# A change to a kernel

A Trainium2 kernel in Tile. Each change is traced through the code before it is run; then its result is given, and at the end why.

## The inputs

From the reference program:

~~~python
D_MODEL = 1024
BATCH = 1
SEQ = 1024
DEPTH = 2
N_EVEN = (DEPTH + 1) // 2
N_ODD = DEPTH // 2
ALPHA = (2.0 * DEPTH) ** 0.25
BETA = (8.0 * DEPTH) ** -0.25
LN_EPS = 1e-5
CONV_DIM = D_MODEL // 2
CONV_WIDTH = 31
SGU_DIM = D_MODEL // 2
SGU_GROUPS = 4
SGU_GROUP_DIM = SGU_DIM // SGU_GROUPS
CHUNK = 128
AB_IN = 2 * CONV_DIM + 2 * SGU_DIM
AB_MIX = CONV_DIM + SGU_DIM
RWKV_HEAD = 64
RWKV_HEADS = D_MODEL // RWKV_HEAD
DECAY_LORA = 64
AAA_LORA = 64
GATE_LORA = 128
GN_EPS = 64e-5
FFN_HIDDEN = -(-8 * D_MODEL // (3 * 256)) * 256
kernel_name = 'hybrid_conv_sgu_rwkv7_deepnorm'
~~~

The reference program's inputs, by name, type and shape:

~~~text
x: float32 [1, 1024, 1024]
ab_w_in: float32 [1, 1024, 2048]
ab_b_in: float32 [1, 2048]
conv_w: float32 [1, 31, 1, 512]
conv_b: float32 [1, 512]
conv_norm_g: float32 [1, 512]
conv_norm_b: float32 [1, 512]
sgu_norm_g: float32 [1, 512]
sgu_norm_b: float32 [1, 512]
sgu_w: float32 [1, 4, 128, 128]
sgu_b: float32 [1, 4, 128]
ab_w_out: float32 [1, 1024, 1024]
ab_b_out: float32 [1, 1024]
rwkv_mu: float32 [1, 6, 1024]
rwkv_w_rkv: float32 [1, 3, 1024, 1024]
rwkv_w0: float32 [1, 1024]
rwkv_w_w1: float32 [1, 1024, 64]
rwkv_w_w2: float32 [1, 64, 1024]
rwkv_a0: float32 [1, 1024]
rwkv_a_w1: float32 [1, 1024, 64]
rwkv_a_w2: float32 [1, 64, 1024]
rwkv_g_w1: float32 [1, 1024, 128]
rwkv_g_w2: float32 [1, 128, 1024]
rwkv_k_k: float32 [1, 1024]
rwkv_k_a: float32 [1, 1024]
rwkv_r_k: float32 [1, 16, 64]
rwkv_ln_g: float32 [1, 1024]
rwkv_ln_b: float32 [1, 1024]
rwkv_w_out: float32 [1, 1024, 1024]
ffn_w_in: float32 [2, 1024, 5632]
ffn_w_out: float32 [2, 2816, 1024]
ln_mix_g: float32 [2, 1024]
ln_mix_b: float32 [2, 1024]
ln_ffn_g: float32 [2, 1024]
ln_ffn_b: float32 [2, 1024]
~~~

## The kernel

This version passes the check below. Parts that the changes do not touch are left out, as marked.

~~~python
from contextlib import ExitStack
import itertools
import math
import concourse.bass as bass
import concourse.tile as tile
from concourse import mybir
from concourse.masks import make_identity
F32 = mybir.dt.float32
F32R = mybir.dt.float32r
F16 = mybir.dt.float16
U8 = mybir.dt.uint8
U32 = mybir.dt.uint32
AF = mybir.ActivationFunctionType
ALU = mybir.AluOpType
PSUM = bass.MemoryType.PSUM
DRAM = bass.MemoryType.DRAM
P = 128
D = 1024
T = 1024
KT = 8
TH = 512
HID = 2816
NHT = HID // P
TAPS = 31
ALPHA = 4.0 ** 0.25
LN_EPS = 1e-5
GN_EPS = 64e-5
CDEC = math.exp(-0.5)
NH = 16
COLS = [("b_in", 12), ("conv_w", 2 * TAPS), ("conv_wp", 2 * 32), ("conv_b", 4), ("cn_g", 4), ("cn_b", 4),
        ("mu", 48), ("w0", 8), ("a0", 8), ("k_k", 8), ("k_a", 8), ("r_k", 8),
        ("mix0_g", 8), ("mix0_b", 8), ("ffn0_g", 8), ("ffn0_b", 8), ("mix1_g", 8), ("mix1_b", 8)]
COFF = {}
_o = 0
for _n, _c in COLS:
    COFF[_n] = _o
    _o += _c
NCOLS = _o
ROWS = ["ab_b_out", "mix0_g", "mix0_b", "ffn0_g", "ffn0_b", "mix1_g", "mix1_b", "ffn1_g", "ffn1_b",
        "rln_g", "rln_b"]
HROWS = ["b_v", "sn_g", "sn_b", "sgu_b"]
class Ctx:
    pass
def f(ap):
    return ap.bitcast(F32)
SLOT = 1056
N_ARENA, N_W, N_RAW, N_T = 34, 9, 3, 8
NB_A, NB_B, NB_C = 3, 3, 2
FIRST = 7
LN_A = {3: (0,), 4: (1,), 5: (2,), 6: (3,)}
JP = 4
KEEP = 6
BANKS = "bbbaaacc"
HP = 4
CH = 64
AHEAD = 4
INV = 1
ORDER = "ICIPCEIPDICPIECDICPICICPDICI"
SCAN_EARLY = 32
E_EARLY, E_LOAD, E_TURN, E_PER, E_LN = 2, (175, 153, 140, 29), 33, 1, 1
CONV_DVE = (0, 1)
CONV_PE = (2, 3)
CONV_B = 1
PUMP = dict(dve=5)
TB = 8
def build(tc, xT, xtok, w_ab, w_abv, w_abo, cols, rows, hrows, sguw, f_in, f_out, w_r, w_k, w_v, w_o,
          l_w1, l_a1, l_g1, l_w2, l_a2, l_g2, out, dbg=None):
    nc = tc.nc
    c = Ctx()
    c.tc, c.nc = tc, nc
    c.first_loads = None
    with ExitStack() as es:
        setup(c, es, rows, hrows)
        dram = es.enter_context(tc.tile_pool(name="dram", bufs=1, space=DRAM))
        xres = dram.tile([T, D], F32, name="xres")
        scr = {n: dram.tile([8, P, 8, P], F32, name=f"scr_{n}") for n in ("R", "K", "KN", "KA", "SW")}
        scrv = dram.tile([T, D], F32, name="scr_v")
        scry = dram.tile([T, D], F32, name="scr_y")
        def show(n, tiles):
            if dbg is not None and n in dbg:
                for i, a in enumerate(tiles):
                    nc.sync.dma_start(dbg[n][i * P:(i + 1) * P, :], a)
        res = [dram.tile([T, D], F32, name=f"res{i}") for i in range(2)]
        hscr = dram.tile([NHT, P, T], F32, name="scr_h")
        xc = phase_a(c, xT, xtok, w_ab, w_abv, w_abo, sguw, cols, res[0])
        def masks():
            c.scan = scan_const(c)
        x1 = ffn(c, 0, xc, f_in, f_out, "mix0", "ffn0", res[0], hscr, fp32_out=True, spill=xres, aside=masks)
        if dbg is not None and "b" in dbg:
            nc.sync.dma_start(dbg["b"], xres)
        scan = phase_d(c, scr, scrv, scry, l_g2)
        phase_c(c, x1, scr, scrv, w_r, w_k, w_v, l_w1, l_a1, l_g1, l_w2, l_a2, scan)
        if dbg is not None and "R" in dbg:
            for n in scr:
                nc.sync.dma_start(dbg[n], scr[n])
            nc.sync.dma_start(dbg["V"], scrv)
        xc = phase_e(c, scry, xres, w_o, scan, res[1])
        if dbg is not None and "Y" in dbg:
            nc.sync.dma_start(dbg["Y"], scry)
        ffn(c, 1, xc, f_in, f_out, "mix1", "ffn1", res[1], hscr, final=out)
def setup(c, es, rows, hrows):
    nc, tc = c.nc, c.tc
    const = es.enter_context(tc.tile_pool(name="const", bufs=1))
    c.pool = es.enter_context(tc.tile_pool(name="arena", bufs=1))
    c.psum = es.enter_context(tc.tile_pool(name="psum", bufs=1, space=PSUM))
    c.const = const
    colt = const.tile([P, NCOLS], F32, name="colt")
    c.colt = colt
    c.col = lambda n, i=0: colt[:, COFF[n] + i:COFF[n] + i + 1]
    c.colr = lambda n, i, k: colt[:, COFF[n] + i:COFF[n] + i + k]
    c.row = lambda n: rows[ROWS.index(n):ROWS.index(n) + 1, :]
    c.hrow = lambda n: hrows[HROWS.index(n):HROWS.index(n) + 1, :]
    c.ident = const.tile([P, P], F32, name="ident")
    make_identity(nc, c.ident)
    c.mhalf = const.tile([P, 64], F32, name="mhalf")
    nc.vector.memset(c.mhalf, -0.5)
def big(c, name, dtype=F32, cols=1024):
    t = c.pool.tile([P, SLOT * 4 // mybir.dt.size(dtype)], dtype, name=name, tag="big", bufs=N_ARENA)
    return t[:, 0:cols]
def tmp(c, name, dtype=F32):
    return c.pool.tile([P, 512], dtype, name=name, tag="t", bufs=N_T)
def small(c, shape, name, tag, bufs=4):
    return c.pool.tile(shape, F32, name=name, tag=tag, bufs=bufs)
def bank(c, which, name, shape=None, dtype=F32):
    return c.psum.tile(shape or [P, 512], dtype, name=name, tag="ps" + which,
                       bufs=dict(a=NB_A, b=NB_B, c=NB_C)[which])
def bcast_row(c, row_ap, n, name):
    t = c.pool.tile([P, 1024], F32, name=name, tag="row", bufs=2)
    c.nc.sync.dma_start(t[:, 0:n], row_ap[:, 0:n].to_broadcast([P, n]))
    return t
def raw_load(c, src, n=1024):
    raw = c.pool.tile([P, 1024], F32, name="wraw", tag="wraw", bufs=N_RAW)
    d = c.nc.sync.dma_start(raw[:, 0:n], src)
    if c.first_loads:
        after(c, d, c.first_loads)
    return raw
def load_unit(c, src, arena=False, lo_eng=None):
    nc = c.nc
    raw = raw_load(c, src)
    if arena:
        hi, lo = big(c, "whi", F32R), big(c, "wlo", F32R)
    else:
        hi = c.pool.tile([P, 1024], F32R, name="whi", tag="w", bufs=N_W)
        lo = c.pool.tile([P, 1024], F32R, name="wlo", tag="w", bufs=N_W)
    nc.scalar.copy(hi, raw)
    (lo_eng or nc.vector).tensor_tensor(lo, raw, f(hi), op=ALU.subtract)
    return hi, lo
def split(c, hi, lo, src, on_act=True, eng=None):
    nc = c.nc
    if on_act:
        nc.scalar.copy(hi, src)
    else:
        nc.vector.tensor_copy(hi, src)
    return (eng or nc.vector).tensor_tensor(lo, src, f(hi), op=ALU.subtract)
def pace(c, ins):
    return after(c, ins, c.last_mm)
def after(c, ins, dep):
    c.tc.add_manual_dep(ins.ins, dep.ins.name, mybir.DependencyInfo(
        mybir.DependencyClass.NoSync, mybir.DependencyReason.SCHED_ONLY), reason="pace")
    return ins
def act_half(c, name):
    r = []
    for q in range(4):
        hi = big(c, f"{name}h", F32R).rearrange("p (k t) -> p k t", k=2)
        lo = big(c, f"{name}l", F32R).rearrange("p (k t) -> p k t", k=2)
        r.append((hi, lo))
    return r
def mm3(c, ps, lhs, rhs, start, stop, ls, rs):
    nc = c.nc
    (ah, al), (bh, bl) = lhs, rhs
    nc.tensor.matmul(ps, ls(ah), rs(bh), start=start, stop=False)
    nc.tensor.matmul(ps, ls(ah), rs(bl), start=False, stop=False)
    c.last_mm = nc.tensor.matmul(ps, ls(al), rs(bh), start=False, stop=stop)
def proj_T(c, ps, unit, xs, m=P):
    for k in range(KT):
        mm3(c, ps, unit, xs[k // 2], k == 0, k == KT - 1, lambda w: w[:, k * m:(k + 1) * m],
            lambda a: a[:, k % 2, 0:TH])
def proj_tok(c, ps, units, xs, t, turn=None):
    for k in range(KT):
        mm3(c, ps, xs[k // 2], units[k // 2], k == 0, k == KT - 1, lambda a: a[:, k % 2, t * P:(t + 1) * P],
            lambda w: w[:, (k % 2) * 512:(k % 2) * 512 + 512])
        if turn:
            turn(k)
def norm_stats(c, n):
    return small(c, [P, n // 512, 6], "bst", f"bst{n // 512}")
def norm(c, dst, src, n, st=None, shift=False):
    nc = c.nc
    if st is None:
        st = norm_stats(c, n)
        for i in range(n // 512):
            nc.vector.bn_stats(st[:, i, :], src[:, i * 512:(i + 1) * 512])
    mv = small(c, [P, 2], "bmv", "bmv")
    nc.vector.bn_aggr(mv, st)
    ve = small(c, [P, 1], "ve", "ve")
    nc.vector.tensor_scalar_add(ve, mv[:, 1:2], LN_EPS)
    r = small(c, [P, 1], "rstd", "rstd")
    c.last_pow = nc.gpsimd.tensor_tensor(r, ve, c.mhalf[:, 0:1], op=ALU.pow)
    if dst is None and not shift:
        return mv[:, 0:1], r
    nb = small(c, [P, 1], "nb", "nb")
    nc.vector.scalar_tensor_tensor(nb, mv[:, 0:1], -1.0, r, op0=ALU.mult, op1=ALU.mult)
    if dst is None:
        return nb, r
    nc.scalar.activation(dst, src, AF.Identity, bias=nb, scale=r)
def ln_to_T(c, acc, tt, gname, dest, norms, fp32_out=False, st=None):
    nc = c.nc
    norm(c, acc, acc, D, st)
    nc.sync.dma_start(norms[tt * P:(tt + 1) * P, :], acc)
    h, col = tt // 4, (tt % 4) * P
    if not fp32_out:
        if tt % 2 == 0:
            for q in range(2):
                dest.x[q][tt // 2] = big(c, "xt").rearrange("p (u k t) -> p u k t", u=2, k=4)
    for q in range(2):
        pt = bank(c, "b", "pt", [P, 4, P])
        for j in range(4):
            nc.tensor.transpose(pt[:, j, :], acc[:, (q * 4 + j) * P:(q * 4 + j + 1) * P], c.ident)
        for j in range(4):
            k = q * 4 + j
            d = dest[h][k // 2][:, k % 2, 1 + col:1 + col + P] if fp32_out else dest.x[q][tt // 2][:, tt % 2, j, :]
            if j % 2 == 0:
                nc.vector.tensor_scalar(d, pt[:, j, :], c.col(gname + "_g", k), c.col(gname + "_b", k),
                                        op0=ALU.mult, op1=ALU.add)
            else:
                nc.scalar.activation(d, pt[:, j, :], AF.Identity, bias=c.col(gname + "_b", k),
                                     scale=c.col(gname + "_g", k))
        if not fp32_out and h == 0 and tt % 2:
            dest.put(c, ("11", "21")[q], tt // 2, dest.x[q][tt // 2])
class Seven:
    def __init__(self):
        self.x, self.B = [[None] * 4, [None] * 4], {}
    def put(self, c, name, u, src):
        if name not in self.B:
            self.B[name] = [tuple(big(c, "xc" + e, F32R).rearrange("p (k t) -> p k t", k=2) for e in "hl")
                            for _ in range(2)]
        s = slice(u % 2 * 256, u % 2 * 256 + 256)
        for e, (hi, lo) in enumerate(self.B[name]):
            v = lambda a: a[:, :, s].rearrange("p k (u t) -> p u k t", u=2)
            split(c, v(hi), v(lo), src[:, :, 2 * e:2 * e + 2, :])
    def combine(self, c):
        sub = lambda d, a, b: c.nc.vector.tensor_tensor(d, a, b, op=ALU.subtract)
        (x11, x12), (x21, x22) = [(x[0:2], x[2:4]) for x in self.x]
        for u in range(2):
            t2 = big(c, "t2").rearrange("p (u k t) -> p u k t", u=2, k=4)
            sub(x11[u], x12[u], x11[u])
            sub(t2, x22[u], x11[u])
            self.put(c, "t2", u, t2)
            sub(x21[u], x21[u], t2)
        for u in range(2):
            self.put(c, "t1", u, x11[u])
        for u in range(2):
            sub(x12[u], x22[u], x12[u])
            self.put(c, "t3", u, x12[u])
        for name, x in (("t4", x21), ("22", x22)):
            for u in range(2):
                self.put(c, name, u, x[u])
def ln_gain(c, x, rows):
    c.nc.gpsimd.tensor_tensor(x, x, rows[0], op=ALU.mult)
    c.nc.gpsimd.tensor_tensor(x, x, rows[1], op=ALU.add)
def ln_rows(c, name):
    return bcast_row(c, c.row(name + "_g"), D, "g_row"), bcast_row(c, c.row(name + "_b"), D, "b_row")
def phase_a(c, xT, xtok, w_ab, w_abv, w_abo, sguw, cols, res):
    nc = c.nc
    xs, loads = [], []
    def load_x(h, qs=range(4)):
        if len(xs) <= h:
            xs.append(act_half(c, "x"))
        for q in qs:
            raw = big(c, "xraw")
            loads.append(nc.sync.dma_start(raw, xT[h, :, q * 1024:(q + 1) * 1024]))
            if len(loads) > 1:
                after(c, loads[-1], loads[-2])
            split(c, xs[h][q][0], xs[h][q][1], raw.rearrange("p (k t) -> p k t", k=2))
    yin = [None] * 4
    consts = {}
    def load_consts():
        ca, cb, cc = big(c, "ca"), big(c, "cb"), big(c, "cc")
        for d, n in ((ca[:, 0:512], "b_v"), (ca[:, 512:], "sn_g"), (cb[:, 0:512], "sn_b"), (cb[:, 512:], "sgu_b")):
            nc.sync.dma_start(d, c.hrow(n).to_broadcast([P, 512]))
            consts[n] = d
        wsT = cc[:, 0:512].rearrange("p (g t) -> p g t", g=4)
        nc.sync.dma_start(wsT, sguw)
        nc.gpsimd.affine_select(wsT, wsT, pattern=[[0, 4], [1, P]], compare_op=ALU.is_ge, fill=0.0, base=0,
                                channel_multiplier=-1)
        consts["wsT"] = wsT
    acc = [None] * 8
    queue, co = {}, []
    def pump(n=None):
        for k, g in list(queue.items()):
            for _ in range(n or PUMP[k]):
                if next(g, "end") == "end":
                    del queue[k]
                    break
    ready = set()
    done = {(j, h): False for j in range(4) for h in range(2)}
    def drain(h):
        while not all(done[j, h] for j in range(4)):
            pump(1)
    def in_proj():
        for j in range(4):
            if j == 0:
# ... lines 302 to 304 left out
                load_x(0, [1, 2, 3])
                nc.sync.dma_start(c.colt, cols)
                load_x(1)
                c.first_loads = loads[FIRST]
            else:
                wv, wg = load_unit(c, w_ab[j]), load_unit(c, w_ab[4 + j])
            for h in range(2):
# ... lines 312 to 318 left out
                if j == h == 0:
                    co.extend([[big(c, "co").rearrange("p (k t) -> p k t", k=2) for _ in range(2)] for _ in range(2)])
                    queue.update(dve=conv_dve())
                    nc.vector.tensor_tensor(same, c.ident[:, 0:32], c.ident[:, 32:64], op=ALU.add)
                    nc.vector.tensor_tensor(same, same, c.ident[:, 64:96], op=ALU.add)
                    nc.vector.tensor_tensor(same, same, c.ident[:, 96:128], op=ALU.add)
                if h == 0:
                    yin[j] = big(c, "yin", cols=30 + T + 2)
                    nc.vector.memset(yin[j][:, 0:30], 0.0)
                    nc.vector.memset(yin[j][:, 30 + T:], 0.0)
# ... lines 329 to 336 left out
    same = c.const.tile([P, 32], F32, name="same")
    Y, Wd = {}, {}
    def shifted(j):
        Y[j] = [big(c, "ysh", cols=1052) for _ in range(4)]
        for g in range(4):
            for s_ in range(4):
                nc.sync.dma_start(Y[j][g][32 * s_:32 * s_ + 32, :], yin[j][32 * g:32 * g + 32, s_:s_ + 1052])
        w = small(c, [P, 32], "wtap", "wtap", 2)
        nc.vector.tensor_copy(w, c.colr("conv_wp", (j - 2) * 32, 32))
        nc.vector.memset(w[96:128, 28:32], 0.0)
        Wd[j] = c.pool.tile([P, 1024], F32, name="wdiag", tag="row", bufs=2)
        nc.vector.tensor_tensor(Wd[j].rearrange("p (b c) -> p b c", c=32), w.unsqueeze(2).to_broadcast([P, 32, 32]),
                                same.unsqueeze(1).to_broadcast([P, 32, 32]), op=ALU.mult)
    def conv_pe(j):
        for h in range(2):
            p = bank(c, "c", "pcv")
            for b in range(TB):
                for g in range(4):
                    c.last_mm = nc.tensor.matmul(
                        p[32 * g:32 * g + 32, :], Wd[j][:, b * P + 32 * g:b * P + 32 * g + 32],
                        Y[j][g][:, h * TH + 4 * b:h * TH + 4 * b + TH], start=b == 0, stop=b == TB - 1,
                        skip_group_check=True)
            nc.scalar.activation(co[h][j // 2][:, j % 2, :], p, AF.Identity, bias=c.col("conv_b", j))
            done[j, h] = True
    def u_proj(j):
        wu = first_u if j == 0 else load_unit(c, w_ab[8 + j])
        for h in range(2):
            pu = bank(c, "a", "pu")
# ... lines 365 to 372 left out
        if j % 2 == 1:
            for h in range(2):
                split(c, yz[h][2 + j // 2][0], yz[h][2 + j // 2][1], u[h][j // 2])
    def v_proj(tt, units, v):
        p = bank(c, "a", "pvv")
        proj_tok(c, p, units, xs[tt // 4], tt % 4)
        v[tt] = tmp(c, "v")
        nc.vector.tensor_tensor(v[tt], p, consts["b_v"], op=ALU.add)
        nc.scalar.activation(v[tt], v[tt], AF.Gelu_apprx_tanh)
        mean, r = norm(c, None, v[tt], 512)
        nc.vector.scalar_tensor_tensor(v[tt], v[tt], mean, consts["sn_g"], op0=ALU.subtract, op1=ALU.mult)
        nc.vector.scalar_tensor_tensor(v[tt], v[tt], r, consts["sn_b"], op0=ALU.mult, op1=ALU.add)
    def v_mix(tt, v):
        h, t = tt // 4, tt % 4
        p = bank(c, "c", "psv", [P, 4, P])
        for g in range(4):
            nc.tensor.matmul(p[:, g, :], v[tt][:, g * P:(g + 1) * P], consts["wsT"][:, g, :], start=True, stop=True)
        for e in range(2):
            nc.vector.tensor_tensor(u[h][e][:, :, t * P:(t + 1) * P], p[:, 2 * e:2 * e + 2, :],
                                    consts["sgu_b"].rearrange("p (g t) -> p g t", g=4)[:, 2 * e:2 * e + 2, :],
                                    op=ALU.add)
    def taps(j, h):
        return (co[h][j // 2][:, j % 2, :], lambda i: yin[j][:, h * TH + i:h * TH + i + TH],
                lambda i: c.col("conv_w", j * TAPS + i), c.col("conv_b", j))
    def conv_dve():
        for j, h in itertools.product(CONV_DVE, range(2)):
            while (j, h) not in ready:
                yield
            o, src, w, b = taps(j, h)
            pace(c, nc.vector.tensor_scalar(o, src(0), w(0), b, op0=ALU.mult, op1=ALU.add))
            for i in range(1, TAPS):
                yield
                pace(c, nc.vector.scalar_tensor_tensor(o, src(i), w(i), o, op0=ALU.mult, op1=ALU.add))
            done[j, h] = True
            yield
    def conv_norm(tt):
        h, t = tt // 4, tt % 4
        pt = bank(c, "b", "ct", [P, 4, P])
        for j in range(4):
            nc.tensor.transpose(pt[:, j, :], co[h][j // 2][:, j % 2, t * P:(t + 1) * P], c.ident)
        nb, r = norm(c, None, pt.rearrange("p j t -> p (j t)"), 512, shift=True)
        for e in range(2):
            nc.scalar.activation(co[h][e][:, :, t * P:(t + 1) * P], pt[:, 2 * e:2 * e + 2, :], AF.Identity, bias=nb,
                                 scale=r)
    def conv_act(tt):
        h, t = tt // 4, tt % 4
        p2 = bank(c, "b", "ct2", [P, 4, P])
        for j in range(4):
            nc.tensor.transpose(p2[:, j, :], co[h][j // 2][:, j % 2, t * P:(t + 1) * P], c.ident)
        ys = tmp(c, "ys").rearrange("p (j t) -> p j t", j=4)
        for j in range(4):
            nc.scalar.activation(ys[:, j, :], p2[:, j, :], AF.Silu, bias=c.col("cn_b", j), scale=c.col("cn_g", j))
        for e in range(2):
            hi, lo = yz[h][e]
            split(c, hi[:, :, t * P:(t + 1) * P], lo[:, :, t * P:(t + 1) * P], ys[:, 2 * e:2 * e + 2, :])
    xc = Seven()
    def ln(tt):
        ln_to_T(c, acc[tt], tt, "mix0", xc, res)
    in_proj()
    load_consts()
    units = [load_unit(c, w_abv[q]) for q in range(4)]
    u = [[big(c, "u").rearrange("p (k t) -> p k t", k=2) for _ in range(2)] for _ in range(2)]
    v = {}
    for tt in range(8):
# ... lines 437 to 455 left out
    for n in range(2):
        nc.sync.dma_start(bo[n], c.row("ab_b_out")[:, n * 512:(n + 1) * 512].to_broadcast([P, 512]))
    units = [load_unit(c, w_abo[q], arena=q >= 4) for q in range(8)]
    def out_proj(tt):
        h, t = tt // 4, tt % 4
        a = acc[tt] = big(c, "acc")
        raw = raw_load(c, xtok[tt * P:(tt + 1) * P, :])
        nc.scalar.activation(a, raw, AF.Copy, scale=ALPHA)
        for n in range(2):
            s = slice(n * 512, (n + 1) * 512)
            nc.gpsimd.tensor_tensor(a[:, s], a[:, s], bo[n], op=ALU.add)
        for n in range(2):
            s = slice(n * 512, (n + 1) * 512)
            p = bank(c, "a", "po")
            for q in range(8):
                mm3(c, p, yz[h][q // 2], units[q], q == 0, q == 7, lambda y: y[:, q % 2, t * P:(t + 1) * P],
                    lambda w: w[:, s])
            nc.vector.tensor_tensor(a[:, s], a[:, s], p, op=ALU.add)
    for tt in range(8):
        out_proj(tt)
        pump()
        if tt == CONV_B:
            drain(1)
            for t in range(4, 8):
                conv_norm(t)
        if tt == CONV_B + 1:
            for t in range(4, 8):
                conv_act(t)
        for t in LN_A.get(tt, ()):
            ln(t)
    for tt in range(4, 8):
        ln(tt)
    return xc
def ffn(c, layer, xc, f_in, f_out, before, lnname, res, hscr, fp32_out=False, final=None, spill=None, aside=None):
    nc = c.nc
    def block(src):
        t_ = c.pool.tile([P, 1024], F32R, name="wb", tag="w", bufs=N_W)
        hi, lo = t_[:, 0:512], t_[:, 512:1024]
        split(c, hi, lo, src)
        return hi, lo
    def prod(ps, w, name, start=False):
        for k in range(4):
            (ah, al), (bh, bl) = w, xc.B[name][k // 2]
            for i, (a_, b_) in enumerate(((ah, bh), (ah, bl), (al, bh))):
                c.last_mm = nc.tensor.matmul(ps, a_[:, k * P:(k + 1) * P], b_[:, k % 2, :],
                                             start=start and k == i == 0, stop=False, skip_group_check=True)
    done = {}
    def first(j, raw):
        keep_ = big(c, "p1")
        p1, sg = keep_[:, 0:512], keep_[:, 512:1024]
        px = bank(c, "a", "px")
        prod(px, block(raw[:, 0:512]), "11", True)
        nc.scalar.copy(p1, px)
        yield
        prod(px, block(raw[:, 512:1024]), "21")
        nc.scalar.activation(sg, px, AF.Silu)
        done[j] = p1, sg
        yield
    def hidden(j):
        raw, rup = raw_load(c, f_in[layer, 2 * j]), raw_load(c, f_in[layer, 2 * j + 1])
        half = None
        if j not in done:
            half = first(j, raw)
            next(half)
        a11, a12, a21, a22 = raw[:, 0:512], raw[:, 512:1024], rup[:, 0:512], rup[:, 512:1024]
        sums = [c.pool.tile([P, 1024], F32, name="sums", tag="row", bufs=2) for _ in range(2)]
        s1, s3, s2, s4 = [t_[:, e * 512:(e + 1) * 512] for t_ in sums for e in range(2)]
# ... lines 523 to 526 left out
        py, pz = bank(c, "b", "py"), bank(c, "c", "pz")
        prod(py, block(s2), "t2", True)
        if half is None:
            p1 = done[j][0]
            u2 = tmp(c, "u2")
            nc.vector.tensor_tensor(u2, py, p1, op=ALU.add)
            prod(pz, block(s1), "t1", True)
            prod(py, block(s3), "t3")
        u3 = tmp(c, "u3")
        if half is not None:
            prod(pz, block(s1), "t1", True)
            next(half)
            p1 = done[j][0]
            u2 = tmp(c, "u2")
            nc.vector.tensor_tensor(u2, py, p1, op=ALU.add)
            prod(py, block(s3), "t3")
        p1, sg = done.pop(j)
        hf = big(c, "hf")
        nc.vector.tensor_tensor(u3, py, p1, op=ALU.add)
        nc.vector.tensor_tensor(u3, pz, u3, op=ALU.add)
        prod(py, block(a22), "t4")
        up = tmp(c, "up")
        nc.vector.tensor_tensor(up, py, p1, op=ALU.add)
        nc.vector.tensor_tensor(hf[:, 0:512], up, sg, op=ALU.mult)
        prod(pz, block(s4), "22")
        nc.vector.tensor_tensor(u2, pz, u2, op=ALU.add)
        nc.scalar.activation(u2, u2, AF.Silu)
        nc.vector.tensor_tensor(hf[:, 512:1024], u3, u2, op=ALU.mult)
        nc.sync.dma_start(hscr[j], hf)
    acc, dest, kept = [None] * 8, [], {}
    def load_hidden(i):
        raw = raw_load(c, hscr[i])
        hi, lo = big(c, "hh", F32R), big(c, "hl", F32R)
        split(c, hi, lo, raw)
        return hi, lo
    def down(n):
        s = slice(n * 512, (n + 1) * 512)
        ps = [None] * 8
        tail = list(range(NHT - KEEP, NHT))
        def mm(tt, i, hs, w):
            if i == 0:
                ps[tt] = bank(c, BANKS[tt], "pd")
            mm3(c, ps[tt], hs, w, i == 0, i == NHT - 1, lambda y: y[:, tt * P:(tt + 1) * P], lambda w_: w_)
            if i == NHT - 1:
                if n == 0:
                    st[tt] = norm_stats(c, D)
                nc.vector.scalar_tensor_tensor(acc[tt][:, s], acc[tt][:, s], ALPHA, ps[tt], op0=ALU.mult, op1=ALU.add)
                nc.vector.bn_stats(st[tt][:, n, :], acc[tt][:, s])
        def load(i):
            hs = kept[i] if i in kept else load_hidden(i)
            if n == 0 and i in tail:
                kept[i] = hs
            return hs, block(raw_load(c, f_out[layer, i][:, s], 512)[:, 0:512])
        for i in range(NHT - KEEP if n else NHT):
            hs, w = load(i)
            if n == i == 0:
                for tt in range(8):
                    acc[tt] = big(c, "acc")
                    nc.sync.dma_start(acc[tt], res[tt * P:(tt + 1) * P, :])
                    ln_gain(c, acc[tt], rows_)
            for tt in range(8):
                mm(tt, i, hs, w)
        if n:
            ops = [load(i) for i in tail]
            for tt in range(8):
                for i, (hs, w) in zip(tail, ops):
                    mm(tt, i, hs, w)
                if final is not None:
                    ln_out(tt)
                elif tt > 1:
                    ln(tt - 2)
            if final is None:
                ln(6)
                ln(7)
    st = [None] * 8
    def ln_out(tt):
        a, rows_ = acc[tt], slice(tt * P, (tt + 1) * P)
        mean, r = norm(c, None, a, D, st[tt])
        if tt < 7:
            nb = small(c, [P, 1], "nb", "nb")
            nc.vector.scalar_tensor_tensor(nb, mean, -1.0, r, op0=ALU.mult, op1=ALU.mult)
        for n in range(2):
            s = slice(n * 512, (n + 1) * 512)
            if n == 0 and tt < 7:
                nc.scalar.activation(a[:, s], a[:, s], AF.Identity, bias=nb, scale=r)
                nc.gpsimd.tensor_tensor(a[:, s], a[:, s], g_row[:, s], op=ALU.mult)
                nc.gpsimd.tensor_tensor(a[:, s], a[:, s], b_row[:, s], op=ALU.add)
            else:
                nc.vector.scalar_tensor_tensor(a[:, s], a[:, s], mean, g_row[:, s], op0=ALU.subtract, op1=ALU.mult)
                nc.vector.scalar_tensor_tensor(a[:, s], a[:, s], r, b_row[:, s], op0=ALU.mult, op1=ALU.add)
            (nc.sync if n else nc.scalar).dma_start(final[rows_, s], a[:, s])
    def ln(tt):
        a = acc[tt]
        if tt % 4 == 0:
            if fp32_out:
                dest.append([big(c, "x1", cols=1056).rearrange("p (k t) -> p k t", k=2) for _ in range(4)])
                for q in range(4):
                    first = dest[-1][q][:, :, 0:1]
                    if tt == 0:
                        nc.vector.memset(first, 0.0)
                    else:
                        nc.vector.tensor_copy(first, dest[0][q][:, :, TH:TH + 1])
            else:
                dest.append(act_half(c, "xf"))
        ln_to_T(c, a, tt, lnname, dest, spill, fp32_out=fp32_out, st=st[tt])
    for j in range(JP):
        for _ in first(j, raw_load(c, f_in[layer, 2 * j])):
            pass
    xc.combine(c)
    for j in range(NHT):
        hidden(j)
        if j == 1 and aside:
            aside()
    rows_ = ln_rows(c, before)
    down(0)
    if final is not None:
        g_row, b_row = ln_rows(c, lnname)
    down(1)
    return dest
def phase_c(c, x1, scr, scrv, w_r, w_k, w_v, l_w1, l_a1, l_g1, l_w2, l_a2, scan):
    nc = c.nc
    sel2 = c.scan.sel2
    ghid = c.ghid = big(c, "ghid")
    def spill(n, k, h, src):
        dst = scr[n][4 * h:4 * h + 4, :, k, :].rearrange("c p t -> p c t")
        nc.sync.dma_start(dst, src.rearrange("p (c t) -> p c t", c=4))
    c.omu = c.const.tile([P, 48], F32, name="omu")
    nc.vector.tensor_scalar(c.omu, c.colr("mu", 0, 48), -1.0, 1.0, op0=ALU.mult, op1=ALU.add)
    jobs = []
    def add(gen, steps):
        jobs.append([gen, steps])
    def step(left=1):
        n = -(-sum(j[1] for j in jobs) // (left + 1))
        for _ in range(n):
            if next(jobs[0][0], "end") == "end":
                assert jobs[0][1] == 1
            jobs[0][1] -= 1
            if not jobs[0][1]:
                jobs.pop(0)
    def flush():
        while jobs:
            step(0)
    def mix(h, i, r):
        for k in range(KT):
            if k % 2 == 0:
                r.append((big(c, "xih", F32R).rearrange("p (k t) -> p k t", k=2),
                          big(c, "xil", F32R).rearrange("p (k t) -> p k t", k=2)))
            x = x1[h][k // 2][:, k % 2, :]
            t_ = tmp(c, "xit")
            nc.scalar.activation(t_, x[:, 0:TH], AF.Copy, scale=c.col("mu", i * 8 + k))
            hi, lo = r[k // 2]
            nc.vector.scalar_tensor_tensor(t_, x[:, 1:1 + TH], c.omu[:, i * 8 + k:i * 8 + k + 1], t_, op0=ALU.mult,
                                           op1=ALU.add)
            split(c, hi[:, k % 2, :], lo[:, k % 2, :], t_)
            if k < KT - 1:
                yield
    def heavy(h, i):
        r = []
        add(mix(h, i, r), KT)
        return r
    def light(h, i, src, m, func, out):
        pair = m == 64
        def steps():
            r = []
            if pair:
                u = c.pool.tile([P, 1024], F32R, name="whl", tag="w", bufs=N_W).rearrange("p (k e m) -> p k e m", k=KT, e=2)
                raw = raw_load(c, src[:, 0:512], 512)[:, 0:512].rearrange("p (k m) -> p k m", k=KT)
                split(c, u[:, :, 0, :], u[:, :, 1, :], raw)
            else:
                u = load_unit(c, src)
            p = bank(c, "b", "pl")
            def mm(k):
                if pair:
                    nc.tensor.matmul(p, u[:, k].rearrange("p e m -> p (e m)"), r[k // 2][0][:, k % 2, 0:TH],
                                     start=k == 0, stop=k == KT - 1, skip_group_check=True)
                    nc.tensor.matmul(p[0:m, :], u[:, k, 0, :], r[k // 2][1][:, k % 2, 0:TH],
                                     start=False, stop=k == KT - 1, skip_group_check=True)
                else:
                    mm3(c, p[0:m, :], u, r[k // 2], k == 0, k == KT - 1, lambda w: w[:, k * m:(k + 1) * m],
                        lambda a: a[:, k % 2, 0:TH])
            for k, _ in enumerate(itertools.chain(mix(h, i, r), (None,))):
                yield
                if k % 2 == 1 and k > 1:
                    mm(k - 3)
                    mm(k - 2)
            mm(KT - 2)
            mm(KT - 1)
            if not pair:
                nc.scalar.activation(out, p, func)
                return
            t_ = tmp(c, "l1")[0:m, :]
            if pair:
                nc.vector.tensor_copy(t_, p[m:, :])
                nc.vector.tensor_tensor(t_, p[0:m, :], t_, op=ALU.add)
                if func is not None:
                    nc.scalar.activation(t_, t_, func)
            else:
                nc.scalar.activation(t_, p[0:m, :], func)
            split(c, out[0][0:m], out[1], t_)
            if pair:
                nc.vector.tensor_copy(out[0][m:], f(out[0][0:m]))
        add(steps(), KT + 1)
    def unit2(src):
        raw = raw_load(c, src)
        u = c.pool.tile([P, 1024], F32R, name="whl", tag="w", bufs=N_W)
        nc.scalar.copy(u, raw)
        nc.vector.tensor_tensor(u[64:], raw[64:], f(u[64:]), op=ALU.subtract)
        return u
    def lora2(u, hid, k):
        p = bank(c, "c", "pl")
        s = slice(k * P, (k + 1) * P)
        nc.tensor.matmul(p, u[:, s], hid[0], start=True, stop=False)
        c.last_mm = nc.tensor.matmul(p, u[0:64, s], hid[1], start=False, stop=True)
        return p
    def low_rank(h):
        hid = []
        for n in range(2):
            t_ = c.pool.tile([P, 1024], F32R, name="hid", tag="row", bufs=2)
            hid.append((t_[:, 0:512], t_[0:64, 512:1024]))
        light(h, 1, l_w1, 64, AF.Tanh, hid[0])
        add(w_steps(h, hid[0]), KT)
        light(h, 4, l_a1, 64, None, hid[1])
        return hid[1]
    def w_steps(h, hw):
        uw = unit2(l_w2)
        for k in range(KT):
            p = lora2(uw, hw, k)
            sw = sp()
            nc.scalar.activation(sw, p, AF.Sigmoid, bias=c.col("w0", k))
            spill("SW", k, h, sw)
            if k < KT - 1:
                yield
    def gate(h):
        light(h, 5, l_g1, P, AF.Sigmoid, ghid[:, h * TH:(h + 1) * TH])
    def do_k(h, ha, xi):
        ua = unit2(l_a2)
        def project(q):
            u = Ctx()
            u.kk = big(c, "kk").rearrange("p (k t) -> p k t", k=2)
            u.aa = big(c, "aa").rearrange("p (k t) -> p k t", k=2)
            pn = bank(c, "b", "pn", [P, 4, 4])
            for e in range(2):
# ... lines 769 to 789 left out
        def normalize(q, u):
            for e in range(2):
# ... lines 792 to 794 left out
                nc.scalar.copy(rx.rearrange("p (t h d) -> p t h d", t=4, h=2),
                               u.rn[:, :, 2 * e:2 * e + 2].unsqueeze(3).to_broadcast([P, 4, 2, 64]))
                for t in range(4):
                    nc.tensor.transpose(pb[:, t * P:(t + 1) * P], rx[:, t * P:(t + 1) * P], c.ident)
# ... lines 799 to 805 left out
        for q in range(4):
            prev, u = u, project(q)
            if prev:
                normalize(q - 1, prev)
        return lambda: normalize(3, u)
    def do_r(h, xi, rest=None):
        for k in range(KT):
            p = bank(c, "a", "pr")
            proj_T(c, p, load_unit(c, w_r[k]), xi)
            r = sp()
            nc.scalar.copy(r, p)
            spill("R", k, h, r)
            if rest and k == 0:
                rest()
            step(KT - 1 - k)
    def do_v(h, xi, rest=None, turn=None):
        for n in range(2):
            units = [load_unit(c, w_v[n, q]) for q in range(4)]
            for t in range(4):
# ... lines 825 to 828 left out
                tt = h * 4 + t
                nc.sync.dma_start(scrv[tt * P:(tt + 1) * P, n * 512:(n + 1) * 512], v)
                if rest and n == t == 0:
                    rest()
                step(7 - n * 4 - t)
# ... lines 834 to 850 left out
    turns = itertools.islice(scan, SCAN_EARLY)
    do_v(1, xv, turn=lambda k: k % 2 and next(turns, None))
def level_view(ap, m, second):
    v = ap.rearrange("p h (b e m) -> p h b e m", e=2, m=m)
    return v[:, :, :, 1 if second else 0, :]
def scan_const(c):
    nc, const = c.nc, c.const
    s = Ctx()
    s.sel2 = const.tile([P, 2], F32, name="sel2")
# ... lines 860 to 864 left out
    s.ident16 = const.tile([P, P], F16, name="ident16")
    nc.vector.tensor_copy(s.ident16, c.ident)
    s.rst = const.tile([P, HP, CH], F32, name="rst")
    nc.vector.memset(s.rst, 1.0)
    nc.vector.memset(s.rst[:, :, 0:1], 0.0)
    s.mA = const.tile([P, HP, 2, CH], U8, name="mA")
    mtmp = tmp(c, "mtmp")
    for i in range(2):
# ... lines 873 to 876 left out
        for e in range(2):
            r = slice(e * 64, e * 64 + 64)
            nc.gpsimd.tensor_copy(s.mA[r, :, i, :], ta[r, r].unsqueeze(1).to_broadcast([64, HP, CH]))
    s.mT, s.mTT = {}, {}
    m = 1
    while m < CH // 2:
        nb = P // (2 * m)
        for which in (0, 1):
            t_ = mtmp[:, 0:P]
            nc.gpsimd.memset(t_, 1.0)
            v = t_.rearrange("p (b e m) -> p b e m", e=2, m=m)
            lo_, hi_ = (-m, 2 * m - 1) if which == 0 else (0, m - 1)
            nc.gpsimd.affine_select(v, v, pattern=[[-2 * m, nb], [0, 2], [0, m]], compare_op=ALU.is_ge,
                                    fill=0.0, base=lo_, channel_multiplier=1)
# ... lines 891 to 893 left out
            d = const.tile([P, HP, 64], U8, name=f"mk{m}_{which}")
            nc.gpsimd.tensor_copy(d.rearrange("p h (b m) -> p h b m", m=m),
                                  v[:, :, which, :].unsqueeze(1).to_broadcast([P, HP, nb, m]))
            (s.mTT if which else s.mT)[m] = d
        m *= 2
    return s
class Ring:
    def __init__(self, c, name, n, count, dtype=F32):
        self.bufs, self.i = [], 0
        per = SLOT * 4 // mybir.dt.size(dtype) // n
        while len(self.bufs) < count:
            t = big(c, name, dtype, cols=per * n)
            for k in range(min(per, count - len(self.bufs))):
                self.bufs.append(t[:, k * n:(k + 1) * n])
    def __call__(self):
        r = self.bufs[self.i % len(self.bufs)]
        self.i += 1
        return r
def phase_d(c, scr, scrv, scry, l_g2):
    nc, tc, sc = c.nc, c.tc, c.scan
    NG = NH // 2 // HP
    W = HP * CH
    NA = INV + 2
    PAIRS = [(k, e) for k in range(HP) for e in range(2)]
    A4 = lambda a: a.rearrange("p (k t) -> p k t", k=HP)
    flat = lambda a: a.rearrange("p a b -> p (a b)")
    half = [slice(0, 64), slice(64, 128)]
    ghid, R1 = c.ghid, {}
    def rings(plan, n, dtype=F32):
        pool, at = Ring(c, plan[0][0], n, sum(k for _, k in plan), dtype).bufs, 0
        for name, k in plan:
            r = Ring.__new__(Ring)
            r.bufs, r.i = pool[at:at + k], 0
            at += k
            R1[name] = r
    rings([("ra", INV + 3), ("bk", 2), ("bktm", NA), ("UV", INV + 3), ("AT", 2 * NA)], 2 * W)
# ... lines 930 to 942 left out
    S = [None] * NG
    fresh = [True]
    def keep(ins):
        if fresh[0]:
            pace(c, ins)
        fresh[0] = False
        c.last_mm = ins
    def mm(*a, **k):
        keep(nc.tensor.matmul(*a, **k))
    def tr(*a):
        keep(nc.tensor.transpose(*a))
    def load(n, ch, g):
        u = Ctx()
        u.n, u.ch, u.g = n, ch, g
        ks = slice(g * HP, (g + 1) * HP)
        at = slice(ch % 2 * CH, ch % 2 * CH + CH)
        src = lambda nm, r=slice(0, P): scr[nm][ch // 2, r, ks, at]
        u.ld = {}
        t_ = tmp(c, "ld")
        for e, nm in enumerate(("SW", "KN")):
            u.ld[nm] = A4(t_[:, e * W:(e + 1) * W])
            nc.sync.dma_start(u.ld[nm], src(nm))
        u.xk = tmp(c, "ld").rearrange("p (k x t) -> p k x t", k=HP, x=2)
        for e in range(2):
            for x, nm in ((e, "K"), (1 - e, "KA")):
                nc.sync.dma_start(u.xk[half[e], :, x, :], src(nm, half[e]))
        u.ld["R"] = A4(R1["R"]())
        nc.sync.dma_start(u.ld["R"], src("R"))
        us[n] = u
    def load_v(u):
        src = scrv[u.ch * CH:(u.ch + 1) * CH, u.g * 2 * W:(u.g + 1) * 2 * W].rearrange(
            "t (k e j) -> t e k j", k=HP, e=2)
        u.UV = R1["UV"]().rearrange("p (e k j) -> p e k j", e=2, k=HP)
        u.V = A4(R1["V"]())
        for e in range(2):
            nc.sync.dma_start(u.UV[half[e], e], src[:, e])
            nc.sync.dma_start(u.V[half[e]], src[:, e])
# ... lines 980 to 1015 left out
        ps = [bank(c, "c", "pA", [P, HP, P]) for _ in range(2)]
# ... lines 1017 to 1050 left out
    def inverse(u):
        L, Tm, Tt = u.L, u.Tm, u.Tt
        v4 = lambda a, m: a.rearrange("p h (b m) -> p h b m", m=m)
        for m in (2, 4, 8, 16, 32):
            G = A4(R1["G"]())
# ... lines 1056 to 1078 left out
            yield
    def chain(u, nxt):
        g, ch = u.g, u.ch
        A, S0 = u.AT, S[g]
        begun = set()
        def add(name, p, l, r):
            mm(p, l, r, start=name not in begun, stop=False, skip_group_check=True)
            begun.add(name)
        def put(name, p, k, e, l, r):
            mm(p[half[e], k, :], l, r, start=(name, e) not in begun, stop=False, skip_group_check=True)
            begun.add((name, e))
# ... lines 1090 to 1109 left out
        py = A4(bank(c, "a", "py")[:, 0:W])
# ... lines 1111 to 1162 left out
    def through(gen):
        for _ in gen:
            pass
    def store(u):
        dst = scry[u.ch * CH:(u.ch + 1) * CH, u.g * 2 * W:(u.g + 1) * 2 * W].rearrange(
            "t (k e j) -> t e k j", k=HP, e=2)
        for e in range(2):
            nc.sync.dma_start(dst[:, e], u.y[half[e]])
    def by_half(name):
        t_ = c.pool.tile([P, 1024], F32, name="hrow", tag="row", bufs=2)[:, 0:512].rearrange(
            "p (g k j) -> p g k j", g=NG, k=HP)
        src = c.row(name).rearrange("o (g k e j) -> o g k e j", g=NG, k=HP, e=2)
        for e in range(2):
            for g in range(NG):
                nc.sync.dma_start(t_[half[e], g], src[:, g, :, e, :].to_broadcast([64, HP, 64]))
        return t_
# ... lines 1179 to 1183 left out
    for i in range(-INV - 1, len(seq)):
# ... lines 1185 to 1201 left out
        if i == 0:
            g2 = c.pool.tile([P, 1024], F32, name="g2", tag="w", bufs=N_W)
# ... lines 1204 to 1215 left out
def phase_e(c, scry, xres, w_o, scan, res):
    nc = c.nc
    acc, xc, ys, st = [None] * 8, Seven(), [None] * 8, [None] * 8
    def last_unit():
        raw, r = raw_load(c, w_o[0, 3]), ([], [])
        for e in range(2):
            src = raw[:, e * 512:(e + 1) * 512]
            for lst, nm in zip(r, ("hi", "lo")):
                lst.append(tmp(c, "wq" + nm, F32R))
            split(c, r[0][e], r[1][e], src)
        return r
# ... lines 1227 to 1230 left out
        acc[tt] = big(c, "acc")
        nc.sync.dma_start(acc[tt], xres[tt * P:(tt + 1) * P, :])
        ln_gain(c, acc[tt], rows_)
        st[tt] = norm_stats(c, D)
# ... lines 1235 to 1242 left out
    def mmh(tt, n, b):
        p = bank(c, b, "po")
        for k in range(KT):
            mm3(c, p, ys[tt], units[n][k // 2], k == 0, k == KT - 1, lambda y_: y_[:, k, :],
                lambda w: w[k % 2] if isinstance(w, list) else w[:, (k % 2) * 512:(k % 2) * 512 + 512])
            yield
        an = acc[tt][:, n * 512:(n + 1) * 512]
        nc.vector.scalar_tensor_tensor(an, an, ALPHA, p, op0=ALU.mult, op1=ALU.add)
        nc.vector.bn_stats(st[tt][:, n, :], an)
    def ln(tt):
        ln_to_T(c, acc[tt], tt, "mix1", xc, res, st=st[tt])
    def early():
        for tt in range(E_EARLY):
            if tt == 0:
                yield from get_y(tt, "c")
            if tt + 1 < E_EARLY:
                yield from get_y(tt + 1, "c")
            yield from mmh(tt, 0, "c")
    def through(gen):
        for _ in gen:
            pass
    total = 32 * sum(ORDER.count(s) for s in "CIP") - SCAN_EARLY
    rows_ = [big(c, "g_row"), c.pool.tile([P, 1024], F32, name="b_row", tag="w", bufs=N_W)]
# ... lines 1266 to 1283 left out
        for tt in range(4 * h, 4 * h + 4):
# ... lines 1285 to 1291 left out
        for tt in range(4 * h, 4 * h + 4):
# ... lines 1293 to 1295 left out
        for tt in range(4 * h + 4 - E_LN, 4 * h + 4):
            ln(tt)
    return xc
def layout(i):
    import numpy as np
    A = lambda n: np.ascontiguousarray(np.asarray(i[n]))
# ... lines 1302 to 1305 left out
    def stat(w, n):
        return np.ascontiguousarray(w.reshape(KT, P, n, P).transpose(2, 1, 0, 3)).reshape(n, P, KT * P)
    def mov(w):
        return np.ascontiguousarray(w.reshape(4, 2, P, 512).transpose(0, 2, 1, 3)).reshape(4, P, 1024)
# ... lines 1310 to 1314 left out
    def taps_by_four(w):
        w = np.concatenate([w, w[-1:]]).reshape(TB, 4, 2, 4, 32)
        return w.transpose(1, 4, 2, 0, 3).reshape(P, 2 * TB * 4)
# ... lines 1318 to 1343 left out
    def l1(w):
        m = w.shape[1]
        t_ = w.reshape(KT, P, m).transpose(1, 0, 2).reshape(P, KT * m)
        return np.ascontiguousarray(np.concatenate([t_] * (1024 // (KT * m)), axis=1))
# ... lines 1348 to 1352 left out
def kernel(**inputs):
# ... lines 1354 to 1358 left out
    for n, a in layout(inputs).items():
        arrays[f"in_{n}_dram"] = a
        args[n] = nc.dram_tensor(f"in_{n}_dram", a.shape, mybir.dt.from_np(a.dtype), kind="ExternalInput").ap()
    args["out"] = nc.dram_tensor("out_0_dram", (T, D), F32, kind="ExternalOutput").ap()
# ... lines 1363 to 1367 left out
~~~

## The check

Each version is built for the chip and then run in the instruction-level simulator with its race detector on. The run must end, and the outputs must be finite and agree with the reference within bounds. A version can fail by a data race, a semaphore race, a deadlock, NaN or inf, wrong values, a read of memory that it has not written, or a refusal by the build. The simulator fills memory that was never written with NaN and refuses most reads of bytes that still belong to an earlier tile. Tile gives a tile its slot at its first write; tiles of one tag take their slots in the order in which the code first writes them, while other ready work may be reordered; a deadlock over slots is found when the kernel is built. The race detector takes semaphore waits and drains, with what follows from them, as order. Queue order serves between TensorE's matmuls and transposes, except in the row-tile case below; on another engine it does not order a compute instruction's write after an earlier compute instruction's read, whatever the distance. It also counts as data races, when nothing orders them, two engines on one PSUM bank and 32-partition quadrant, reads included; two matmuls from different row tiles of one tiling mode into one bank and quadrant; and two Pool instructions in which different Q7 cores both read or both write the same 16 partitions, the cores being counted from each operand's start partition. A wait on an engine's compute instruction covers its earlier compute instructions. Most reads of SBUF or PSUM bytes last written under another tensor's name are refused, padding included.

## Change 1, to the kernel above

~~~diff
--- before.py
+++ after.py
@@ -50,6 +50,7 @@
 LN_A = {3: (0,), 4: (1,), 5: (2,), 6: (3,)}
 JP = 4
 KEEP = 6
+ACC_AT = 4
 BANKS = "bbbaaacc"
 HP = 4
 CH = 64
@@ -124,9 +125,11 @@
 def bank(c, which, name, shape=None, dtype=F32):
     return c.psum.tile(shape or [P, 512], dtype, name=name, tag="ps" + which,
                        bufs=dict(a=NB_A, b=NB_B, c=NB_C)[which])
-def bcast_row(c, row_ap, n, name):
+def bcast_row(c, row_ap, n, name, late=False):
     t = c.pool.tile([P, 1024], F32, name=name, tag="row", bufs=2)
-    c.nc.sync.dma_start(t[:, 0:n], row_ap[:, 0:n].to_broadcast([P, n]))
+    d = c.nc.sync.dma_start(t[:, 0:n], row_ap[:, 0:n].to_broadcast([P, n]))
+    if late:
+        pace(c, d)
     return t
 def raw_load(c, src, n=1024):
     raw = c.pool.tile([P, 1024], F32, name="wraw", tag="wraw", bufs=N_RAW)
@@ -257,8 +260,8 @@
 def ln_gain(c, x, rows):
     c.nc.gpsimd.tensor_tensor(x, x, rows[0], op=ALU.mult)
     c.nc.gpsimd.tensor_tensor(x, x, rows[1], op=ALU.add)
-def ln_rows(c, name):
-    return bcast_row(c, c.row(name + "_g"), D, "g_row"), bcast_row(c, c.row(name + "_b"), D, "b_row")
+def ln_rows(c, name, late=False):
+    return [bcast_row(c, c.row(name + e), D, e[1] + "_row", late) for e in ("_g", "_b")]
 def phase_a(c, xT, xtok, w_ab, w_abv, w_abo, sguw, cols, res):
     nc = c.nc
     xs, loads = [], []
@@ -488,10 +491,12 @@
     return xc
 def ffn(c, layer, xc, f_in, f_out, before, lnname, res, hscr, fp32_out=False, final=None, spill=None, aside=None):
     nc = c.nc
-    def block(src):
+    def block(src, behind=None):
         t_ = c.pool.tile([P, 1024], F32R, name="wb", tag="w", bufs=N_W)
         hi, lo = t_[:, 0:512], t_[:, 512:1024]
-        split(c, hi, lo, src)
+        last = split(c, hi, lo, src)
+        if behind is not None:
+            after(c, last, behind)
         return hi, lo
     def prod(ps, w, name, start=False):
         for k in range(4):
@@ -552,45 +557,58 @@
         nc.vector.tensor_tensor(u2, pz, u2, op=ALU.add)
         nc.scalar.activation(u2, u2, AF.Silu)
         nc.vector.tensor_tensor(hf[:, 512:1024], u3, u2, op=ALU.mult)
-        nc.sync.dma_start(hscr[j], hf)
-    acc, dest, kept = [None] * 8, [], {}
+        if j < NHT - 2:
+            nc.sync.dma_start(hscr[j], hf)
+        else:
+            fresh[j] = hf
+    acc, dest, kept, fresh = [None] * 8, [], {}, {}
     def load_hidden(i):
-        raw = raw_load(c, hscr[i])
+        raw = fresh.pop(i) if i in fresh else raw_load(c, hscr[i])
         hi, lo = big(c, "hh", F32R), big(c, "hl", F32R)
         split(c, hi, lo, raw)
         return hi, lo
     def down(n):
         s = slice(n * 512, (n + 1) * 512)
         ps = [None] * 8
-        tail = list(range(NHT - KEEP, NHT))
-        def mm(tt, i, hs, w):
-            if i == 0:
+        order = [NHT - 2, NHT - 1] + list(range(NHT - 2))
+        keep_ = order[-KEEP:]
+        if n:
+            order = keep_[-1:] + order[:-KEEP] + keep_[:-1]
+        tail = order[-KEEP + 1:] if n else []
+        def mm(tt, at, hs, w):
+            if at == 0:
                 ps[tt] = bank(c, BANKS[tt], "pd")
-            mm3(c, ps[tt], hs, w, i == 0, i == NHT - 1, lambda y: y[:, tt * P:(tt + 1) * P], lambda w_: w_)
-            if i == NHT - 1:
+            mm3(c, ps[tt], hs, w, at == 0, at == NHT - 1, lambda y: y[:, tt * P:(tt + 1) * P], lambda w_: w_)
+            if at == NHT - 1:
                 if n == 0:
                     st[tt] = norm_stats(c, D)
                 nc.vector.scalar_tensor_tensor(acc[tt][:, s], acc[tt][:, s], ALPHA, ps[tt], op0=ALU.mult, op1=ALU.add)
-                nc.vector.bn_stats(st[tt][:, n, :], acc[tt][:, s])
-        def load(i):
+                evicted.append(nc.vector.bn_stats(st[tt][:, n, :], acc[tt][:, s]))
+        def load(at):
+            i = order[at]
+            if n == 0 and i in fresh:
+                pace(c, nc.sync.dma_start(hscr[i], fresh[i]))
+            w = block(raw_load(c, f_out[layer, i][:, s], 512)[:, 0:512], evicted[-1] if n and 0 < at < 3 else None)
             hs = kept[i] if i in kept else load_hidden(i)
-            if n == 0 and i in tail:
+            if n == 0 and i in keep_:
                 kept[i] = hs
-            return hs, block(raw_load(c, f_out[layer, i][:, s], 512)[:, 0:512])
-        for i in range(NHT - KEEP if n else NHT):
-            hs, w = load(i)
-            if n == i == 0:
-                for tt in range(8):
-                    acc[tt] = big(c, "acc")
-                    nc.sync.dma_start(acc[tt], res[tt * P:(tt + 1) * P, :])
-                    ln_gain(c, acc[tt], rows_)
+            return hs, w
+        for at in range(NHT - len(tail)):
+            hs, w = load(at)
+            if n == 0 and 0 <= at - ACC_AT < 8:
+                tt = at - ACC_AT
+                acc[tt] = big(c, "acc")
+                pace(c, nc.sync.dma_start(acc[tt], res[tt * P:(tt + 1) * P, :]))
+                ln_gain(c, acc[tt], rows_)
+            if n == 0 and final is not None and at == ACC_AT + 9:
+                last_rows.extend(ln_rows(c, lnname, True))
             for tt in range(8):
-                mm(tt, i, hs, w)
+                mm(tt, at, hs, w)
         if n:
-            ops = [load(i) for i in tail]
+            ops = [load(NHT - len(tail) + x) for x in range(len(tail))]
             for tt in range(8):
-                for i, (hs, w) in zip(tail, ops):
-                    mm(tt, i, hs, w)
+                for x, (hs, w) in enumerate(ops):
+                    mm(tt, NHT - len(tail) + x, hs, w)
                 if final is not None:
                     ln_out(tt)
                 elif tt > 1:
@@ -598,10 +616,12 @@
             if final is None:
                 ln(6)
                 ln(7)
+    evicted, last_rows = [], []
     st = [None] * 8
     def ln_out(tt):
         a, rows_ = acc[tt], slice(tt * P, (tt + 1) * P)
         mean, r = norm(c, None, a, D, st[tt])
+        g_row, b_row = last_rows
         if tt < 7:
             nb = small(c, [P, 1], "nb", "nb")
             nc.vector.scalar_tensor_tensor(nb, mean, -1.0, r, op0=ALU.mult, op1=ALU.mult)
@@ -639,8 +659,6 @@
             aside()
     rows_ = ln_rows(c, before)
     down(0)
-    if final is not None:
-        g_row, b_row = ln_rows(c, lnname)
     down(1)
     return dest
 def phase_c(c, x1, scr, scrv, w_r, w_k, w_v, l_w1, l_a1, l_g1, l_w2, l_a2, scan):
~~~

### Trace

1. Hunks in order.
- `ACC_AT = 4`: a position in the down loop.
- `bcast_row(..., late)`: tag "row" (2 slots), an optional scheduling edge on the DMA.
- `ln_rows`: returns a list, names "g_row" and "b_row".
- `block(src, behind)`: tag "w" (9 slots), an optional edge on the DVE subtract.
- `hidden`: for j = 20, 21 `hf` (tag "big", 34 slots) is held in `fresh` and not stored at once.
- `load_hidden`: takes the held tile.
- `down`: new `order`, `keep_`, `tail`. Weights come before hidden tiles, `acc` loads spread over positions 4 to 11, last rows at position 13, `evicted` records `bn_stats`.
- `ln_out`: rows come from `last_rows`. The old `ln_rows` call between the two `down` calls is gone.

2. Indices. NHT = 22, KEEP = 6. For n = 0, `order` = [20, 21, 0..19] and `keep_` = [14..19]. For n = 1, `keep_` is taken before reassignment, so `order` = [19] + [20, 21, 0..13] + [14..18], which is 1 + 16 + 5 = 22 entries, each once. `tail` = [14..18]. The main loop runs at = 0..16 and `ops` uses at = 17..21. `start` falls at at = 0 and `stop` at at = 21, one bank per tt under "bbbaaacc" (3 + 3 + 2 = 8). Nothing is added twice or missed.

3. Is `hscr[20]` written before it is read? In down(0), load(0) runs `pace(c, nc.sync.dma_start(hscr[i], fresh[i]))` before `fresh.pop(i)`. In down(1) positions 1 and 2 read `hscr[20]` and `hscr[21]`. `hscr` is a DRAM pool tile, so its write-to-read dependency is tracked. The split's source is `hf`, with both halves written in `hidden` in the layout that was stored. The values agree.

4. Big slots at the turn. `Seven.B` holds 7 names × 4 = 28 tiles. With hf20, hf21 and p1(21) that is 31. Then hh20 and hl20 make 33, hh21 34, and hl21 needs one release. p1(21) ends at `tensor_tensor(up, py, p1)`, which waits on none of the later tiles. The paced store of `hscr[21]` follows the position 0 matmuls, which need only hh20 and hl20. Later, 8 acc + 12 kept leave 14 slots for streaming. No cycle here.

5. Rows. `rows_` fills both "row" slots until `ln_gain` for tt = 7 at at = 11. `last_rows` is written at at = 13, after those reads, and the slot dependency covers the reuse. `ACC_AT + 9` = 13 is hit once, only with `final`. `g_row, b_row = last_rows` unpacks two tiles. `acc[7]` exists from at = 11, before the eviction at at = 21.

6. Raw and weight slots. Each `load` writes the weight raw before the hidden raw, in code order, over 3 "wraw" slots. `tail` needs 5 "w" tiles of 9. These hold if each `block` can finish, which depends on the new edge.

7. The new edge. In down(1), at = 1 and at = 2 call `block(..., evicted[-1] if n and 0 < at < 3 else None)`. After down(0) `evicted` has 8 entries, so `evicted[-1]` is `nc.vector.bn_stats(st[7][:, 0, :], acc[7][:, s])`. `after(c, last, behind)` schedules the low-part subtract of position 1 after that `bn_stats`. Can that `bn_stats` always be scheduled before position 1 of down(1)?

8. It needs a slot for `st[7]`. `norm_stats` is `small(c, [P, n // 512, 6], "bst", f"bst{n // 512}")`; for D = 1024 the tag is "bst2". `small` has `bufs=4` and the call passes no other value. So 4 slots serve `st[0]`..`st[7]`.
- The first write of each `st[tt]` is its `bn_stats` with n = 0.
- st[0], st[1], st[2] and st[3] take the four slots.
- st[4] needs one of them released.
- The last accessor of `st[0]` is `nc.vector.bn_aggr(mv, st)` inside `norm`, called from `ln(0)` or `ln_out(0)`, both in the tail of down(1). Before that, `st[0][:, 1, :]` is written by the n = 1 eviction.

9. Does this count refute the passing code, which has the same 8 tiles in 4 slots? Resolve it. Before the change no matmul or bank eviction of down(1) depends on `bn_stats` of tt = 4..7, n = 0. The PSUM banks are freed by `scalar_tensor_tensor(acc[tt][:, s], ...)`, which does not touch `st`. That `bn_stats` reads acc columns 0:512, while down(1) writes 512:1024, so it can be put off. The scheduler may run all of down(1) for tt = 0, then `ln(0)`, release st[0], and only then issue `bn_stats` for tt = 4. First writes of the tag stay in code order while other ready work passes. So the old code builds because these statistics could slip into down(1).

10. With the edge, follow the chain in layer 0, where down(1) is met first.
- The position 1 subtract of down(1) waits for `bn_stats` st[7], n = 0.
- That one comes behind the first writes of st[4]..st[6] in the tag, and the four tiles need the slots of st[0]..st[3].
- st[0] is released after `bn_aggr` in `ln(0)`, which needs `bn_stats(st[0][:, 1, :], ...)`, which needs `ps[0]` complete at at = 21.
- `ps[0]` includes position 1: `mm3` runs `nc.tensor.matmul(ps, ls(ah), rs(bl), ...)`, and `bl` is the `lo` half written by the position 1 subtract.

The chain closes on itself. Position 2 has the same cycle.

11. Is there a way out? The edge is NoSync, but it still sets scheduling order, as `pace` uses it: the subtract cannot be placed before the `bn_stats`. No other "bst2" tile can free a slot, since st[0]..st[3] hold all four and each needs its own n = 1 statistics. Tiles with n = 512 use "bst1". The partly omitted phase_e comes later and cannot release these. In layer 1 `ln_out` gives the same cycle.

12. Remaining places. The edges on `hscr` stores, `acc` loads and late rows all point to matmuls traced earlier, whose inputs do not depend on the paced DMA, so they close. The subtract and the `bn_stats` are both DVE operations on SBUF with unchanged operands, so no legality question arises.

13. Weighing. No index, data or lifetime fault was found elsewhere. The one fault is the ordering edge from position 1 of down(1) back to a statistic that cannot get its slot until down(1) has finished for tt = 0..3. It holds on every schedule, and a slot deadlock is found when the kernel is built, before any simulated access. The forecast is a deadlock over tag "bst2".

Verdict before the run: it deadlocks (chance of passing: 4 in 100).

### Result

The version deadlocked.

~~~text
DeadlockException: Deadlock detected!
Tile bst_6567 (needed by I-6569, InstBNStats from kernel.py::586) is waiting for a slot of tag 'bst2' of pool 'arena' (bufs=4); all of that tag's slots are held by bst_6543, bst_6549, bst_6555, bst_6561.
Tile wraw_6940 (needed by I-6941, InstDMACopy from kernel.py::136) is waiting for a slot of tag 'wraw' (without tag= or offset=, a tile's tag is its name) of pool 'arena' (bufs=3); all of that tag's slots are held by wraw_6625, wraw_6660, wraw_6910.
Tile hh_6912 (needed by I-6914, InstTensorCopy from kernel.py::154) is waiting for a slot of tag 'big' of pool 'arena' (bufs=34); all of that tag's slots are held by acc_5913, acc_5952, acc_5991, acc_6030, acc_6069, acc_6108, acc_6147, acc_6186, hh_6361, hh_6396, hh_6431, hh_6466, hh_6501, hh_6632, hh_6667, hh_6702, hh_6737, hh_6772, hh_6807, hh_6842, hh_6877, hl_6362, hl_6397, hl_6432, hl_6467, hl_6502, hl_6633, hl_6668, hl_6703, hl_6738, hl_6773, hl_6808, hl_6843, hl_6878.
If the tiles on a line above must be live at the same time, raise bufs= for their tag or give some of them another tag.
  line 1381, in kernel: with tile.TileContext(nc) as tc:
~~~

## Trying a fix

Step 10 found it: `bst_6567` is `st[4]`, needed by the BNStats I-6569, and the four holders are `st[0]` to `st[3]`. The edge must mark the bank's eviction without needing a "bst2" slot; `scalar_tensor_tensor` does, and costs no SBUF, unlike four more slots.

~~~diff
--- before.py
+++ after.py
@@ -583,6 +583,7 @@
                 if n == 0:
                     st[tt] = norm_stats(c, D)
-                nc.vector.scalar_tensor_tensor(acc[tt][:, s], acc[tt][:, s], ALPHA, ps[tt], op0=ALU.mult, op1=ALU.add)
-                evicted.append(nc.vector.bn_stats(st[tt][:, n, :], acc[tt][:, s]))
+                evicted.append(nc.vector.scalar_tensor_tensor(acc[tt][:, s], acc[tt][:, s], ALPHA, ps[tt], op0=ALU.mult,
+                                                              op1=ALU.add))
+                nc.vector.bn_stats(st[tt][:, n, :], acc[tt][:, s])
         def load(at):
             i = order[at]
~~~

The position 1 and 2 subtracts now follow the eviction of `ps[7]`, which needs only its matmuls and `acc[7]`. The statistics of tt = 4 to 7 can again slip into down(1), as in the passing code. The "wraw" and "big" lines fit consequences of the stalled matmuls: 8 acc, 10 kept and 16 streamed tiles fill 34 slots. No space is added. A second slot cycle that this one hid, in the new tail or in layer 1, is the remaining risk. Chance of passing: 84 in 100.

The patched version passed the check.

The run confirms that the edge on `bn_stats` caused the stop and that no second slot cycle stood behind it; the patched version was not run on a chip. The patch cures the fault. It gives up the n = 0 statistics, that of tt = 7 and those ahead of it in the tag, having to come before the two subtracts. The try's "must mark the bank's eviction" is too strong: any earlier instruction free of the held slots and of the work held back would break the cycle.

## Why change 1 failed

The deciding rule comes from the check's statement: Tile gives a tile its slot at its first write, and the tiles of one tag are first written in code order. A scheduling edge to such a write therefore waits for every slot before it in the tag. Before the change no matmul of down(1) waited for a statistic of down(0), and banks were freed without one, so the later statistics could slip into down(1).

On a chip. The build stops while the instructions are being ordered, so no program exists and nothing reaches a chip.

The trace in hindsight. The forecast was right. Steps 7 to 10 decided it, and step 9 explains correctly why the same count built before.

Step 6 is false in "Each `load` writes the weight raw before the hidden raw": kept and fresh tiles take no hidden raw. Of 22 loads each, down(0) takes 20 (not positions 0 and 1) and down(1) takes 16 (not position 0 or the five of the tail).

Step 4 is false in "p1(21) ends at `tensor_tensor(up, py, p1)`": `sg` is the other half of the same tile, so the tile ends at the multiply by `sg` that follows. That multiply waits on none of the later tiles either, so nothing changes.

The result bears out step 11: the NoSync edge does bind the order in which slots are given. Step 12's edges on stores, `acc` loads and late rows also stand in the patched version, which passed. No step that decided the case rested on left-out lines.

To carry over. When a new scheduling edge makes early work of a pass wait for a statistic or other late instruction, see whether it is the first write of a pool tile, and count the slots of that tile's tag: if the earlier tiles that only the held-back work can release leave no slot for it, the build deadlocks, even though the edge names no tile.
